# A change to a kernel

A Trainium2 kernel in Tile for eight cores. Each change is traced through the code before it is run; then its result is given, and at the end why.

## The inputs

From the reference program:

~~~python
D_MODEL = 1024
BATCH = 1
SEQ = 256
DEPTH = 2
HEAD_DIM = 64
MIX_WIDTH = D_MODEL
DIFF_WIDTH = MIX_WIDTH // 2
MOBA_WIDTH = MIX_WIDTH - DIFF_WIDTH
DIFF_HEADS = DIFF_WIDTH // (2 * HEAD_DIM)
DIFF_V_DIM = 2 * HEAD_DIM
MOBA_HEADS = MOBA_WIDTH // HEAD_DIM
PROJ_WIDTH = 3 * DIFF_WIDTH + 3 * MOBA_WIDTH
N_BIAS_HEADS = DIFF_HEADS + MOBA_HEADS
D_FF = ((8 * D_MODEL // 3 + 127) // 128) * 128
CONV_WIDTH = 3
DIFF_Q_BLOCK = 128
MOBA_BLOCK = 256
MOBA_TOPK = 3
MOBA_Q_CHUNK = 64
REL_BUCKETS = 32
REL_MAX_EXACT = REL_BUCKETS // 2
REL_MAX_DISTANCE = 1024
NORM_EPS = 1e-6
kernel_name = "hymba_diffattn_moba_convffn_trunk"
_drawn_inputs = setup_float32
def setup_float32(seed: int = 0) -> dict:
    key = jax.random.key(0)
    ks = jax.random.split(key, 14)
    f32 = jnp.float32
    nrm = lambda k, s: jax.random.normal(k, s, f32)
    resid = (2 * DEPTH) ** -0.5
    return {
        'x': nrm(ks[0], (BATCH, SEQ, D_MODEL)),
        'ln_attn_g': 1.0 + 0.02 * nrm(ks[1], (DEPTH, D_MODEL)),
        'w_in': nrm(ks[2], (DEPTH, D_MODEL, PROJ_WIDTH)) * D_MODEL ** -0.5,
        'qk_norm_g': 1.0 + 0.02 * nrm(ks[3], (DEPTH, 4, HEAD_DIM)),
        'diff_lambda': 0.1 * nrm(ks[4], (DEPTH, 4, HEAD_DIM)),
        'diff_subln_g': 1.0 + 0.02 * nrm(ks[5], (DEPTH, DIFF_V_DIM)),
        'w_out': nrm(ks[6], (DEPTH, MIX_WIDTH, D_MODEL)) * MIX_WIDTH ** -0.5 * resid,
        'ln_ffn_g': 1.0 + 0.02 * nrm(ks[7], (DEPTH, D_MODEL)),
        'w_up': nrm(ks[8], (DEPTH, D_MODEL, 2 * D_FF)) * D_MODEL ** -0.5,
        'conv_w': nrm(ks[9], (DEPTH, CONV_WIDTH, 2 * D_FF)) * CONV_WIDTH ** -0.5,
        'conv_b': 0.02 * nrm(ks[10], (DEPTH, 2 * D_FF)),
        'w_down': nrm(ks[11], (DEPTH, D_FF, D_MODEL)) * D_FF ** -0.5 * resid,
        'rel_bias': 0.5 * nrm(ks[12], (REL_BUCKETS, N_BIAS_HEADS)),
    }
def setup_float32(seed=0):
    import zlib
    import numpy as np
    out = dict(_drawn_inputs(seed))
    spreads = {}
    factors = {'ln_attn_g': 4.034,
     'qk_norm_g': 5.848,
     'diff_subln_g': 7.175,
     'ln_ffn_g': 4.862,
     'conv_b': 4.899}
    for name, (base, spread) in spreads.items():
        noise = np.random.default_rng([zlib.crc32(name.encode()), seed]).standard_normal(out[name].shape)
        drawn = base * np.exp(spread * noise) if base else spread * noise
        out[name] = __import__('jax').numpy.asarray(drawn.astype(out[name].dtype))
    for name, factor in factors.items():
        out[name] = (out[name] * factor).astype(out[name].dtype)
    return out
def setup_inputs():
    return {k: jnp.asarray(v).astype(jnp.bfloat16) for k, v in setup_float32(0).items()}
~~~

## The kernel

This version passes the check below.

~~~python
import math
import numpy as np
import ml_dtypes
import concourse.bass as bass
import concourse.tile as tile
from concourse import mybir
BF = mybir.dt.bfloat16
FP = mybir.dt.float16
F32 = mybir.dt.float32
AF = mybir.ActivationFunctionType
OP = mybir.AluOpType
AX = mybir.AxisListType
EPS = 1e-6
NEG = -1.0e30
MT = [(0, 128), (128, 128), (256, 96)]
def input_shard_spec():
    c8 = ("core_a", "core_b", "hbm")
    return {"w_out": (None, None, c8), "w_down": (None, c8, None)}
def _bucket(n):
    n = np.maximum(n, 0)
    nf = np.maximum(n, 16).astype(np.float32)
    large = 16 + (np.log(nf / np.float32(16)) / np.float32(math.log(1024 / 16)) * np.float32(16)).astype(np.int32)
    large = np.minimum(large, 31)
    return np.where(n < 16, n, large)
def _consts():
    c = np.zeros((128, 640), np.float32)
    c[:, 0:128] = np.eye(128)
    c[0:64, 128:192] = 1.0 / 64
    c[64:128, 192:256] = 1.0 / 64
    c[:, 256:384] = 1.0 / 1024
    c[:, 384:512] = 1.0 / 128
    c[:, 512:640] = np.fliplr(np.eye(128))
    e = np.zeros((33, 384), np.float32)
    for j in range(384):
        dist = 255 - j
        if dist >= 0:
            e[int(_bucket(np.array([dist]))[0]), j] = 1.0
        else:
            e[32, j] = NEG
    f = np.zeros((2, 128, 264), np.float32)
    f[0, :, 0:256] = 1.0
    f[1, :, 0:64] = 1.0
    f[1, :, 192:256] = 1.0
    f[0, :, 256], f[0, :, 257], f[0, :, 258] = 1.0, -0.5, 0.0
    f[1, :, 256], f[1, :, 257], f[1, :, 258] = 0.0, 0.0, 1.0
    return c.astype(ml_dtypes.bfloat16), e.astype(ml_dtypes.bfloat16), f.astype(ml_dtypes.bfloat16)
def kernel(tc, ins, outs):
    nc = tc.nc
    x_in, w_in, w_out, w_up, w_down = ins["x"], ins["w_in"], ins["w_out"], ins["w_up"], ins["w_down"]
    out = outs[0]
    V, A, T, G = nc.vector, nc.scalar, nc.tensor, nc.gpsimd
    np_c, np_e, np_f = _consts()
    c_dram = nc.inline_tensor(np_c, "consts_a")
    e_dram = nc.inline_tensor(np_e, "consts_e")
    f_dram = nc.inline_tensor(np_f, "consts_f")
    pid = nc.sync.partition_id()
    c4 = pid % 4
    g4 = pid // 4
    cbase = c4 * 128 + g4 * 1536
    apid = nc.scalar.partition_id()
    ac4, ag4 = apid % 4, apid // 4
    gpid = nc.gpsimd.partition_id()
    gg4 = gpid // 4
    scr = nc.dram_tensor("bias_scr", [2, 384], BF)
    LAM0 = [0.8 - 0.6 * math.exp(-0.3 * i) for i in range(2)]
    with tc.sbuf_pool(name="sb", bufs=1) as P, tc.psum_pool(name="ps", bufs=8) as PS, tc.sbuf_pool(name="wk", bufs=2) as W:
        A.preload_act_table_set("natural_log_exp_and_others")
        def ps(shape, dtype=F32):
            return PS.tile(shape, dtype, name="ps", tag="ps")
        def wt(shape, dtype, name):
            return W.tile(shape, dtype, name=name, tag=name)
        def bc(ap, axis, n):
            shp = list(ap.shape)
            if axis == 1:
                return ap.rearrange("p (o t) -> p o t", o=1).to_broadcast([shp[0], n, shp[1]])
            return ap.rearrange("p (t o) -> p t o", o=1).to_broadcast([shp[0], shp[1], n])
        D, DA, DG = nc.sync.dma_start, nc.scalar.dma_start, nc.gpsimd.dma_start
        xtok = P.tile([128, 2, 1024], BF, name="xtok")
        xsl = P.tile([128, 2, 128], BF, name="xsl")
        win = [P.tile([128, 3, 8, 128], BF, name=f"win{l}") for l in range(2)]
        wo = [P.tile([128, 8, 128], BF, name=f"wo{l}") for l in range(2)]
        wup = [P.tile([128, 8, 2, 352], BF, name=f"wup{l}") for l in range(2)]
        wdn = [P.tile([128, 3, 1024], BF, name=f"wdn{l}") for l in range(2)]
        cst = P.tile([128, 640], BF, name="cst")
        fcs = P.tile([128, 264], BF, name="fcs")
        rows = P.tile([64, 128], BF, name="rows")
        rowg = P.tile([16, 128], BF, name="rowg")
        lamr = P.tile([128, 2, 4, 64], BF, name="lamr")
        esel = P.tile([33, 384], BF, name="esel")
        relb = P.tile([32, 4], BF, name="relb")
        cw = P.tile([16, 352], BF, name="cw")
        cb = P.tile([1, 2, 2, 352], BF, name="cb")
        bsel = P.tile([33, 2], BF, name="bsel")
        bias = P.tile([128, 2, 256], BF, name="bias")
        ident, blk64, on1k, on128, flip = (cst[:, 128 * i:128 * i + 128] for i in range(5))
        def load_win(l, s):
            return D(out=win[l][:, s], in_=w_in[l, :, bass.ds(cbase + 512 * s, 128)].rearrange("(t p) c -> p t c", p=128))
        def load_wo(l):
            return D(out=wo[l][:], in_=w_out[l].rearrange("(t p) c -> p t c", p=128))
        def load_up(l, g, hf):
            return D(out=wup[l][:, 4 * hf:4 * hf + 4, g, :], in_=w_up[l, 512 * hf:512 * hf + 512, bass.ds(pid * 352 + 2816 * g, 352)].rearrange("(t p) c -> p t c", p=128))
        def load_dn(l, t):
            o, n = MT[t]
            return D(out=wdn[l][0:n, t, :], in_=w_down[l, o:o + n])
        V.memset(rows[:], 0.0)
        V.memset(cw[:], 0.0)
        V.memset(bsel[32:33, :], 1.0)
        epsb = P.tile([128, 1], F32, name="epsb")
        V.memset(epsb[:], EPS)
        eps2 = P.tile([128, 1], F32, name="eps2")
        V.memset(eps2[:], EPS * EPS)
        eps8 = P.tile([8, 128], F32, name="eps8")
        V.memset(eps8[:], EPS)
        one8 = P.tile([8, 128], F32, name="one8")
        V.memset(one8[:], 1.0)
        ones = P.tile([1, 128], BF, name="ones")
        V.memset(ones[:], 1.0)
        ub = [P.tile([128, 2, 258], FP, name=f"ub{t}") for t in range(3)]
        for t in range(3):
            V.memset(ub[t][:, :, 0:2], 0.0)
        D(out=xtok[:, 0], in_=x_in[0, 0:128])
        D(out=cst[:], in_=c_dram[:, :])
        D(out=rowg[:], in_=ins["ln_attn_g"].rearrange("l (k p) -> (l k) p", p=128))
        DA(out=relb[:, 0:1], in_=ins["rel_bias"][:, bass.ds(ac4, 1)])
        DA(out=relb[:, 1:3], in_=ins["rel_bias"][:, bass.ds(ac4 * 2 + 4, 2)])
        DA(out=fcs[:], in_=f_dram[bass.ds(ag4, 1)].rearrange("o p f -> (o p) f"))
        DA(out=esel[:], in_=e_dram[:, :])
        D(out=xtok[:, 1], in_=x_in[0, 128:256])
        for s in (1, 0, 2):
            load_win(0, s)
        for l in range(2):
            for d in range(2):
                DG(out=rows[32 + 2 * l:34 + 2 * l, 64 * d:64 * d + 64], in_=ins["qk_norm_g"][l, bass.ds(gg4 * 2, 2), :])
        DG(out=lamr[:], in_=ins["diff_lambda"][:, :, :].partition_broadcast(128))
        DG(out=rows[40:42, :], in_=ins["diff_subln_g"][:, :])
        for g in range(2):
            DG(out=cw[8 * g:8 * g + 6, :], in_=ins["conv_w"][:, :, bass.ds(gpid * 352 + 2816 * g, 352)].rearrange("l j c -> (l j) c"))
            DG(out=cb[:, :, g, :], in_=ins["conv_b"][:, bass.ds(gpid * 352 + 2816 * g, 352)].rearrange("(o l) c -> o l c", o=1))
        DG(out=xsl[:], in_=x_in[0, :, bass.ds(gpid * 128, 128)].rearrange("(a p) c -> p a c", p=128))
        DG(out=rows[0:2, :], in_=ins["ln_attn_g"][:, bass.ds(gpid * 128, 128)])
        DG(out=rows[2:4, :], in_=ins["ln_ffn_g"][:, bass.ds(gpid * 128, 128)])
        yT = [[P.tile([128, 8, 128], FP, name=f"yT{l}{a}") for a in range(2)] for l in range(2)]
        x2T = [[P.tile([128, 8, 128], BF, name=f"x2T{l}{a}") for a in range(2)] for l in range(2)]
        st2 = [[P.tile([8, 128], F32, name=f"st2{l}{a}") for a in range(2)] for l in range(2)]
        rb = [[P.tile([128, 8, 128], BF, name=f"rb{l}{a}") for a in range(2)] for l in range(2)]
        x3T = [P.tile([128, 8, 128], BF, name=f"x3T{a}") for a in range(2)]
        st3 = [P.tile([8, 128], F32, name=f"st3{a}") for a in range(2)]
        oall = [P.tile([128, 1024], BF, name=f"oall{a}") for a in range(2)]
        shared = sum(yT, []) + sum(x2T, []) + sum(st2, []) + sum(rb, []) + x3T + st3 + oall
        idf = P.tile([128, 128], FP, name="idf")
        gA = P.tile([128, 16], F32, name="gA")
        gT = P.tile([128, 48], F32, name="gT")
        flg = P.tile([128, 8], F32, name="flg")
        fd, nh, fm = flg[:, 0:1], flg[:, 1:2], flg[:, 2:3]
        gqk = P.tile([128, 2], F32, name="gqk")
        cf = P.tile([128, 2], F32, name="cf")
        subg = P.tile([128, 2], F32, name="subg")
        dg = P.tile([128, 2, 2, 3, 3, 128], BF, name="dg")
        cwT = P.tile([128, 3, 16], F32, name="cwT")
        vmask = fcs[:, 0:256].rearrange("p (m e) -> p m e", m=2)
        kn = [P.tile([128, 256], FP, name=f"kn{l}") for l in range(2)]
        vm = [P.tile([128, 2, 2, 128], FP, name=f"vm{l}") for l in range(2)]
        xg0 = [P.tile([128, 8, 128], FP, name=f"xg0{a}") for a in range(2)]
        gate_on = {}
        def hold(name, ins_):
            gate_on[name] = ins_.ins
        def after(dma, name):
            tc.add_manual_dep(dma.ins, gate_on[name].name, mybir.DependencyInfo(mybir.DependencyClass.Sync, mybir.DependencyReason.DATA), reason="load pacing")
        with tc.collective(replica_groups=[list(range(8))], shared_outs=[t[:] for t in shared], sems=len(shared)) as cc, tc.manual_schedule(engines={mybir.EngineType.PE, mybir.EngineType.Activation, mybir.EngineType.DVE, mybir.EngineType.Pool, mybir.EngineType.SP}):
            sems = list(cc.sems)
            def exchange(dst, src, pattern, rearr=False):
                s = sems.pop(0)
                if rearr:
                    n = cc.remote_dma_broadcast_einops(dst, src, remote_sem=s, rearrange=pattern)
                else:
                    n = cc.remote_dma_broadcast_einops(dst, src, remote_sem=s, repeat=pattern)
                cc.wait_inc(s, n, acquire=[dst])
            def setup_bias():
                V.tensor_copy(idf[:], ident)
                tr = ps([128, 16], BF)
                T.transpose(tr[:], rowg[:], ident[0:16, 0:16])
                V.tensor_copy(gA[:], tr[:])
                V.tensor_copy(flg[:], fcs[:, 256:264])
                bt = P.tile([32, 2], F32, name="bt")
                V.tensor_scalar(bt[:], relb[:, 1:3], flg[0:32, 2:3], None, op0=OP.mult)
                for i in range(2):
                    V.scalar_tensor_tensor(bsel[0:32, i:i + 1], relb[:, 0:1], flg[0:32, 0:1], bt[:, i:i + 1], op0=OP.mult, op1=OP.add)
                bv = ps([2, 384])
                T.matmul(bv[:], lhsT=bsel[:], rhs=esel[:], start=True, stop=True)
                bvs = P.tile([2, 384], BF, name="bvs")
                V.tensor_copy(bvs[:], bv[:])
                D(out=scr[:, :], in_=bvs[:])
                s_ap = scr[:, :]
                D(out=bias[:], in_=bass.AP(s_ap.tensor, s_ap.offset, [[1, 128], [384, 2], [1, 256]]))
            def setup_params():
                trb = ps([128, 48], BF)
                T.transpose(trb[:], rows[0:48, :], ident[0:48, 0:48])
                V.tensor_copy(gT[:], trb[:])
                for l in range(2):
                    V.scalar_tensor_tensor(gqk[:, l:l + 1], gT[:, 32 + 2 * l:33 + 2 * l], 0.125, gT[:, 33 + 2 * l:34 + 2 * l], op0=OP.mult, op1=OP.mult)
            def setup_lam():
                lp = P.tile([128, 2, 2, 64], F32, name="lp")
                V.tensor_tensor(lp[:], lamr[:, :, 0::2, :], lamr[:, :, 1::2, :], op=OP.mult)
                ls = P.tile([128, 4], F32, name="ls")
                V.tensor_reduce(ls[:], lp[:].rearrange("p l i d -> p (l i) d"), axis=AX.X, op=OP.add)
                le = P.tile([128, 4], F32, name="le")
                A.activation(le[:], ls[:], AF.Exp)
                for l in range(2):
                    V.scalar_tensor_tensor(cf[:, l:l + 1], le[:, 2 * l + 1:2 * l + 2], -LAM0[l], le[:, 2 * l:2 * l + 1], op0=OP.add, op1=OP.subtract)
                    V.scalar_tensor_tensor(cf[:, l:l + 1], cf[:, l:l + 1], fd, fm, op0=OP.mult, op1=OP.add)
                    V.tensor_scalar(subg[:, l:l + 1], gT[:, 40 + l:41 + l], 1.0 - LAM0[l], None, op0=OP.mult)
                    V.scalar_tensor_tensor(subg[:, l:l + 1], subg[:, l:l + 1], fd, fm, op0=OP.mult, op1=OP.add)
            def setup_conv():
                for t, (o, n) in enumerate(MT):
                    tr2 = ps([128, 16], BF)
                    T.transpose(tr2[0:n, :], cw[:, o:o + n], ident[0:16, 0:16])
                    V.tensor_copy(cwT[0:n, t, :], tr2[0:n, :])
            def conv_diag(l, t, eng):
                o, n = MT[t]
                for g in range(2):
                    for j in range(3):
                        c = 8 * g + 3 * l + j
                        eng.tensor_scalar(dg[0:n, l, g, t, j, 0:n], ident[0:n, 0:n], cwT[0:n, t, c:c + 1], 1.0, op0=OP.mult, op1=OP.mult)
            def norm_in(a):
                htok = wt([128, 1024], FP, f"htok{a}")
                ssq = wt([128, 1], F32, f"ssq{a}")
                A.activation(htok[:], xtok[:, a, :], AF.Square, accum_out=ssq[:])
                lnx = wt([128, 1], F32, f"lnx{a}")
                A.activation(lnx[:], ssq[:], AF.Ln, scale=1.0 / 1024, bias=epsb[:])
                rx = wt([128, 1], F32, f"rx{a}")
                A.activation(rx[:], lnx[:], AF.Exp, scale=-0.5)
                yield 1.8
                V.tensor_scalar(htok[:], xtok[:, a, :], rx[:], None, op0=OP.mult)
                yield 0.4
                for hf in range(2):
                    tp = ps([128, 4, 128], FP)
                    for k in range(4):
                        T.transpose(tp[:, k, :], htok[:, (4 * hf + k) * 128:(4 * hf + k + 1) * 128], idf[:])
                    V.tensor_tensor(xg0[a][:, 4 * hf:4 * hf + 4, :], tp[:], bc(gA[:, 4 * hf:4 * hf + 4], 2, 128), op=OP.mult)
                    yield 0.6
            def attn(l, a):
                nk = a + 1
                tok = slice(128 * a, 128 * a + 128)
                wi = win[l]
                xT = xg0[a] if l == 0 else x3T[a]
                pkq = ps([128, 2, 128])
                for i, s in enumerate((1, 0)):
                    for k in range(8):
                        mm = T.matmul(pkq[:, i, :], lhsT=wi[:, s, k, :], rhs=xT[:, k, :], start=k == 0, stop=k == 7)
                        if i == 0 and k == 0:
                            hold(f"attn{l}{a}", mm)
                yield 0.9
                ksq = wt([128, 2, 128], FP if l == 0 else BF, f"ksq{l}{a}")
                A.activation(ksq[:], pkq[:], AF.Square)
                pv = ps([128, 128])
                for k in range(8):
                    T.matmul(pv[:], lhsT=xT[:, k, :], rhs=wi[:, 2, k, :], start=k == 0, stop=k == 7)
                yield 0.5
                pn_ = ps([128, 2, 128])
                if l:
                    mt = ps([128, 1])
                    T.matmul(mt[:], lhsT=st3[a][:], rhs=one8[:, 0:1], start=True, stop=True)
                    T.matmul(pn_[:], lhsT=eps8[:], rhs=bc(st3[a][:], 1, 2), start=True, stop=False)
                T.matmul(pn_[:], lhsT=blk64, rhs=ksq[:], start=l == 0, stop=True)
                if l == 0:
                    V.tensor_tensor(vm[l][:, a], bc(pv[:], 1, 2), vmask, op=OP.mult)
                yield 0.3
                rkq = wt([128, 2, 128], F32, f"rkq{a}")
                A.activation(rkq[:], pn_[:], AF.Ln, bias=(eps2 if l else epsb)[:])
                if l:
                    rt = wt([128, 2], F32, f"rt{a}")
                    A.activation(rt[:, 0:1], mt[:], AF.Ln, bias=epsb[:])
                yield 0.6
                A.activation(rkq[:], rkq[:], AF.Exp, scale=-0.5)
                if l:
                    A.activation(rt[:, 1:2], rt[:, 0:1], AF.Exp, scale=-0.5)
                yield 0.55
                V.tensor_tensor(kn[l][:, tok], pkq[:, 0, :], rkq[:, 0, :], op=OP.mult)
                qn = wt([128, 128], FP, f"qn{a}")
                V.scalar_tensor_tensor(qn[:], pkq[:, 1, :], gqk[:, l:l + 1], rkq[:, 1, :], op0=OP.mult, op1=OP.mult)
                scs = []
                for m in range(2):
                    sc = ps([128, 128 * nk])
                    T.matmul(sc[:], lhsT=flip, rhs=bias[:, m, 128 * (1 - a):256], start=True, stop=False)
                    scs.append(sc)
                yield 0.6
                for m in range(2):
                    T.matmul(scs[m][:], lhsT=qn[64 * m:64 * m + 64, :], rhs=kn[l][64 * m:64 * m + 64, 0:128 * nk], start=False, stop=True)
                yield 0.25
                if l:
                    V.scalar_tensor_tensor(vm[l][:, a], bc(pv[:], 1, 2), rt[:, 1:2], vmask, op0=OP.mult, op1=OP.mult)
                pes, sms = [], []
                for m in range(2):
                    nmx = wt([128, 1], F32, f"nmx{m}{a}")
                    V.tensor_reduce(nmx[:], scs[m][:], axis=AX.X, op=OP.max, negate=True)
                    yield 0.3
                    pe = wt([128, 128 * nk], FP, f"pe{m}{a}")
                    sm = wt([128, 1], F32, f"sm{m}{a}")
                    A.activation(pe[:], scs[m][:], AF.Exp, bias=nmx[:], accum_out=sm[:])
                    pes.append(pe)
                    sms.append(sm)
                yield 0.35
                pts = []
                for m in range(2):
                    rec = wt([128, 1], F32, f"rec{m}{a}")
                    V.reciprocal(rec[:], sms[m][:])
                    pn = wt([128, 128 * nk], FP, f"pn{m}{a}")
                    if m == 0:
                        V.tensor_scalar(pn[:], pes[m][:], rec[:], None, op0=OP.mult)
                    else:
                        V.tensor_scalar(pn[:], pes[m][:], rec[:], cf[:, l:l + 1], op0=OP.mult, op1=OP.mult)
                    yield 0.25
                    tp = ps([128, nk, 128], FP)
                    for kt in range(nk):
                        T.transpose(tp[:, kt, :], pn[:, kt * 128:(kt + 1) * 128], idf[:])
                    pt = wt([128, nk, 128], FP, f"pt{m}{a}")
                    pts.append((pt, tp))
                for m in range(2):
                    yield 0.2
                    if m == 0:
                        V.tensor_copy(pts[m][0][:], pts[m][1][:])
                    else:
                        A.copy(pts[m][0][:], pts[m][1][:])
                yield 0.3
                py = ps([128, 128])
                for m in range(2):
                    for kt in range(nk):
                        T.matmul(py[:], lhsT=vm[l][:, kt, m, :], rhs=pts[m][0][:, kt, :], start=m + kt == 0, stop=m == 1 and kt == nk - 1)
                yield 0.3
                ysq = wt([128, 128], BF, f"ysq{a}")
                A.activation(ysq[:], py[:], AF.Square)
                yield 0.35
                pyn = ps([128, 128])
                T.matmul(pyn[:], lhsT=on128, rhs=ysq[:], start=True, stop=True)
                yield 0.2
                ry = wt([128, 128], F32, f"ry{a}")
                A.activation(ry[:], pyn[:], AF.Ln, bias=epsb[:])
                yield 0.35
                A.activation(ry[:], ry[:], AF.Exp, scale=nh)
                yield 0.4
                ys = wt([128, 128], FP, f"ys{a}")
                V.scalar_tensor_tensor(ys[:], py[:], subg[:, l:l + 1], ry[:], op0=OP.mult, op1=OP.mult)
                yield 0.3
                exchange(yT[l][a][:], ys[:], "R p f -> S p R f")
                yield 1.7
            resid = {}
            def send_x(px, gcol, xdst, sdst, key):
                xs = wt([128, 128], BF, f"xs{key[-1]}")
                V.tensor_scalar(xs[:], px[:], gT[:, gcol:gcol + 1], None, op0=OP.mult)
                sq = wt([128, 128], BF, f"sq{key[-1]}")
                A.activation(sq[:], px[:], AF.Square)
                yield 0.3
                exchange(xdst, xs[:], "R p f -> S p R f")
                pst = ps([1, 128])
                T.matmul(pst[:], lhsT=on1k[:, 0:1], rhs=sq[:], start=True, stop=True)
                yield 0.2
                srow = wt([1, 128], F32, f"srow{key[-1]}")
                V.tensor_copy(srow[:], pst[:])
                yield 0.25
                exchange(sdst, srow[:], "R p f -> S (R p) f")
                hi = P.tile([128, 128], BF, name=f"hi{key}")
                lo = P.tile([128, 128], BF, name=f"lo{key}")
                A.copy(hi[:], px[:])
                yield 0.4
                V.tensor_tensor(lo[:], px[:], hi[:], op=OP.subtract)
                resid[key] = (hi, lo)
            def proj(l, a):
                px = ps([128, 128])
                if l == 0:
                    T.matmul(px[:], lhsT=xsl[:, a, :], rhs=ident, start=True, stop=False)
                else:
                    for i in range(2):
                        T.matmul(px[:], lhsT=ident, rhs=resid[f"m{a}"][i][:], start=i == 0, stop=False)
                for h in range(8):
                    mm = T.matmul(px[:], lhsT=wo[l][:, h, :], rhs=yT[l][a][:, h, :], start=False, stop=h == 7)
                    if h == 0:
                        hold(f"proj{l}{a}", mm)
                yield 0.55
                yield from send_x(px, 2 + l, x2T[l][a][:], st2[l][a][:], f"p{l}{a}")
                yield 0.9
            def ffn(l, a):
                xT = x2T[l][a]
                act = wt([128, 3, 128], BF, f"act{a}")
                lo = 2 + 128 * a
                pus, pcs = [], []
                rr = wt([128, 128], F32, f"rr{a}")
                def silu(t):
                    n = MT[t][1]
                    pc = pcs[t]
                    ee = wt([128, 128], F32, f"ee{a}")
                    A.activation(ee[0:n], pc[0:n, 0, :], AF.Exp, scale=-1.0)
                    yield 0.35
                    e1 = wt([128, 128], F32, f"e1{a}")
                    V.tensor_scalar(e1[0:n], ee[0:n], 1.0e18, 1.0, op0=OP.min, op1=OP.add)
                    yield 0.2
                    A.activation(ee[0:n], e1[0:n], AF.Ln)
                    yield 0.35
                    A.activation(e1[0:n], ee[0:n], AF.Exp, scale=-1.0)
                    yield 0.35
                    ag = wt([128, 128], F32, f"ag{a}")
                    V.tensor_tensor(ag[0:n], pc[0:n, 0, :], e1[0:n], op=OP.mult)
                    V.tensor_tensor(act[0:n, t, :], pc[0:n, 1, :], ag[0:n], op=OP.mult)
                def conv(t):
                    o, n = MT[t]
                    V.tensor_tensor(ub[t][0:n, :, lo:lo + 128], pus[t][0:n], bc(rr[0:n], 1, 2), op=OP.mult)
                    yield 0.35
                    pc = ps([128, 2, 128])
                    pcs.append(pc)
                    for g in range(2):
                        T.matmul(pc[0:n, g, :], lhsT=cb[:, l, g, o:o + n], rhs=ones[:], start=True, stop=False)
                        for j in range(3):
                            T.matmul(pc[0:n, g, :], lhsT=dg[0:n, l, g, t, j, 0:n], rhs=ub[t][0:n, g, 128 * a + j:128 * a + j + 128], start=False, stop=j == 2)
                def up(t):
                    o, n = MT[t]
                    pu = ps([128, 2, 128])
                    pus.append(pu)
                    for g in range(2):
                        for k in range(8):
                            mm = T.matmul(pu[0:n, g, :], lhsT=wup[l][:, k, g, o:o + n], rhs=xT[:, k, :], start=k == 0, stop=k == 7)
                            if t == 0 and g == 0 and k == 0:
                                hold(f"ffn{l}{a}", mm)
                up(0)
                yield 0.4
                pst = ps([128, 128])
                T.matmul(pst[:], lhsT=one8[:], rhs=st2[l][a][:], start=True, stop=True)
                yield 0.5
                A.activation(rr[:], pst[:], AF.Ln, bias=epsb[:])
                yield 0.4
                up(1)
                A.activation(rr[:], rr[:], AF.Exp, scale=-0.5)
                yield 0.35
                yield from conv(0)
                up(2)
                yield 0.5
                yield from conv(1)
                yield 0.1
                yield from silu(0)
                yield from conv(2)
                yield from silu(1)
                yield from silu(2)
                yield 0.35
                part = wt([128, 8, 128], BF, f"part{a}")
                for i in range(4):
                    pd = ps([128, 2, 128])
                    for m in range(2):
                        mm = 2 * i + m
                        for t, (o, n) in enumerate(MT):
                            T.matmul(pd[:, m, :], lhsT=wdn[l][0:n, t, mm * 128:(mm + 1) * 128], rhs=act[0:n, t, :], start=t == 0, stop=t == 2)
                    yield 0.35
                    if i % 2 == 0:
                        A.copy(part[:, 2 * i:2 * i + 2, :], pd[:])
                    else:
                        V.tensor_copy(part[:, 2 * i:2 * i + 2, :], pd[:])
                yield 0.4
                exchange(rb[l][a][:], part[:], "R p S f -> S p R f", rearr=True)
                yield 1.7
            def merge(l, a):
                hi, lo = resid[f"p{l}{a}"]
                pr = ps([128, 128])
                if l == 0:
                    T.matmul(pr[:], lhsT=ident, rhs=hi[:], start=True, stop=False)
                    T.matmul(pr[:], lhsT=ident, rhs=lo[:], start=False, stop=False)
                    for r in range(8):
                        mm = T.matmul(pr[:], lhsT=ident, rhs=rb[l][a][:, r, :], start=False, stop=r == 7)
                        if r == 0:
                            hold(f"merge{l}{a}", mm)
                    yield 0.55
                    yield from send_x(pr, 1, x3T[a][:], st3[a][:], f"m{a}")
                    yield 0.9
                else:
                    T.matmul(pr[:], lhsT=hi[:], rhs=ident, start=True, stop=False)
                    T.matmul(pr[:], lhsT=lo[:], rhs=ident, start=False, stop=False)
                    for r in range(8):
                        T.matmul(pr[:], lhsT=rb[l][a][:, r, :], rhs=ident, start=False, stop=r == 7)
                    yield 0.55
                    os_ = wt([128, 128], BF, f"os{a}")
                    V.tensor_copy(os_[:], pr[:])
                    yield 0.3
                    exchange(oall[a][:], os_[:], "R p f -> S p (R f)")
                    yield 1.7
                    D(out=out[0, 128 * a:128 * a + 128, :], in_=oall[a][:])
                    yield 0.1
            def stream(a):
                for l in range(2):
                    yield from attn(l, a)
                    yield from proj(l, a)
                    yield from ffn(l, a)
                    if l == 0 and a == 1:
                        pass
                    yield from merge(l, a)
            def need(name):
                while name not in gate_on:
                    yield 0.3
            def background():
                setup_params()
                yield 1.0
                setup_conv()
                for t in range(3):
                    conv_diag(0, t, G)
                yield 1.0
                setup_lam()
                load_wo(0)
                for hf in range(2):
                    for g in range(2):
                        load_up(0, g, hf)
                yield 3.0
                for t in range(3):
                    conv_diag(1, t, G)
                for t in range(3):
                    load_dn(0, t)
                yield from need("proj00")
                for s in (1, 0, 2):
                    after(load_win(1, s), "proj00")
                yield from need("ffn00")
                after(load_wo(1), "ffn00")
                yield from need("ffn01")
                for hf in range(2):
                    after(load_up(1, 0, hf), "ffn01")
                yield from need("merge01")
                for hf in range(2):
                    after(load_up(1, 1, hf), "merge01")
                yield from need("attn11")
                for t in range(3):
                    after(load_dn(1, t), "attn11")
            def run(*streams):
                clock = [[t0, i, s] for i, (t0, s) in enumerate(streams)]
                while clock:
                    c = min(clock)
                    try:
                        c[0] += next(c[2])
                    except StopIteration:
                        clock.remove(c)
            setup_bias()
            def head_stream(a):
                yield from norm_in(a)
                yield from stream(a)
            run((0.0, head_stream(0)), (1.2, head_stream(1)), (2.5, background()))
~~~

## The check

Each version is built for the chip and then run in the instruction-level simulator with its race detector on. The run must end, and the outputs must be finite and agree with the reference within bounds. A version can fail by a data race, a semaphore race, a deadlock, NaN or inf, wrong values, a read of memory that it has not written, or a refusal by the build. The simulator fills memory that was never written with NaN and refuses most reads of bytes that still belong to an earlier tile. Tile gives a tile its slot at its first write; tiles of one tag take their slots in the order in which the code first writes them, while other ready work may be reordered; a deadlock over slots is found when the kernel is built.

## Change 1, to the kernel above

~~~diff
--- before.py
+++ after.py
@@ -63,7 +63,7 @@
     gg4 = gpid // 4
     scr = nc.dram_tensor("bias_scr", [2, 384], BF)
     LAM0 = [0.8 - 0.6 * math.exp(-0.3 * i) for i in range(2)]
-    with tc.sbuf_pool(name="sb", bufs=1) as P, tc.psum_pool(name="ps", bufs=8) as PS, tc.sbuf_pool(name="wk", bufs=2) as W:
+    with tc.sbuf_pool(name="sb", bufs=1) as P, tc.psum_pool(name="ps", bufs=7) as PS, tc.psum_pool(name="pw", bufs=1) as PW, tc.sbuf_pool(name="wk", bufs=2) as W:
         A.preload_act_table_set("natural_log_exp_and_others")
         def ps(shape, dtype=F32):
             return PS.tile(shape, dtype, name="ps", tag="ps")
@@ -85,6 +85,7 @@
         fcs = P.tile([128, 264], BF, name="fcs")
         rows = P.tile([64, 128], BF, name="rows")
         rowg = P.tile([16, 128], BF, name="rowg")
+        rows2 = P.tile([16, 128], BF, name="rows2")
         lamr = P.tile([128, 2, 4, 64], BF, name="lamr")
         esel = P.tile([33, 384], BF, name="esel")
         relb = P.tile([32, 4], BF, name="relb")
@@ -103,15 +104,19 @@
             o, n = MT[t]
             return D(out=wdn[l][0:n, t, :], in_=w_down[l, o:o + n])
         V.memset(rows[:], 0.0)
+        V.memset(rows2[:], 0.0)
         V.memset(cw[:], 0.0)
         V.memset(bsel[32:33, :], 1.0)
         epsb = P.tile([128, 1], F32, name="epsb")
         V.memset(epsb[:], EPS)
         eps2 = P.tile([128, 1], F32, name="eps2")
         V.memset(eps2[:], EPS * EPS)
-        eps8 = P.tile([8, 128], F32, name="eps8")
-        V.memset(eps8[:], EPS)
-        one8 = P.tile([8, 128], F32, name="one8")
+        epsf = P.tile([8, 128], F32, name="epsf")
+        V.memset(epsf[:], EPS)
+        eps8 = P.tile([8, 2, 128], BF, name="eps8")
+        V.tensor_copy(eps8[:, 0, :], epsf[:])
+        V.tensor_tensor(eps8[:, 1, :], epsf[:], eps8[:, 0, :], op=OP.subtract)
+        one8 = P.tile([8, 128], BF, name="one8")
         V.memset(one8[:], 1.0)
         ones = P.tile([1, 128], BF, name="ones")
         V.memset(ones[:], 1.0)
@@ -128,23 +133,23 @@
         D(out=xtok[:, 1], in_=x_in[0, 128:256])
         for s in (1, 0, 2):
             load_win(0, s)
-        for l in range(2):
-            for d in range(2):
-                DG(out=rows[32 + 2 * l:34 + 2 * l, 64 * d:64 * d + 64], in_=ins["qk_norm_g"][l, bass.ds(gg4 * 2, 2), :])
+        for d in range(2):
+            DG(out=rows[32:40, 64 * d:64 * d + 64], in_=ins["qk_norm_g"].rearrange("l i d -> (l i) d"))
+        for g in range(2):
+            DG(out=cw[8 * g:8 * g + 6, :], in_=ins["conv_w"][:, :, bass.ds(gpid * 352 + 2816 * g, 352)].rearrange("l j c -> (l j) c"))
         DG(out=lamr[:], in_=ins["diff_lambda"][:, :, :].partition_broadcast(128))
         DG(out=rows[40:42, :], in_=ins["diff_subln_g"][:, :])
+        DG(out=xsl[:], in_=x_in[0, :, bass.ds(gpid * 128, 128)].rearrange("(a p) c -> p a c", p=128))
+        DG(out=rows2[0:2, :], in_=ins["ln_attn_g"][:, bass.ds(gpid * 128, 128)])
+        DG(out=rows2[2:4, :], in_=ins["ln_ffn_g"][:, bass.ds(gpid * 128, 128)])
         for g in range(2):
-            DG(out=cw[8 * g:8 * g + 6, :], in_=ins["conv_w"][:, :, bass.ds(gpid * 352 + 2816 * g, 352)].rearrange("l j c -> (l j) c"))
             DG(out=cb[:, :, g, :], in_=ins["conv_b"][:, bass.ds(gpid * 352 + 2816 * g, 352)].rearrange("(o l) c -> o l c", o=1))
-        DG(out=xsl[:], in_=x_in[0, :, bass.ds(gpid * 128, 128)].rearrange("(a p) c -> p a c", p=128))
-        DG(out=rows[0:2, :], in_=ins["ln_attn_g"][:, bass.ds(gpid * 128, 128)])
-        DG(out=rows[2:4, :], in_=ins["ln_ffn_g"][:, bass.ds(gpid * 128, 128)])
         yT = [[P.tile([128, 8, 128], FP, name=f"yT{l}{a}") for a in range(2)] for l in range(2)]
         x2T = [[P.tile([128, 8, 128], BF, name=f"x2T{l}{a}") for a in range(2)] for l in range(2)]
-        st2 = [[P.tile([8, 128], F32, name=f"st2{l}{a}") for a in range(2)] for l in range(2)]
+        st2 = [[P.tile([8, 128], BF, name=f"st2{l}{a}") for a in range(2)] for l in range(2)]
         rb = [[P.tile([128, 8, 128], BF, name=f"rb{l}{a}") for a in range(2)] for l in range(2)]
         x3T = [P.tile([128, 8, 128], BF, name=f"x3T{a}") for a in range(2)]
-        st3 = [P.tile([8, 128], F32, name=f"st3{a}") for a in range(2)]
+        st3 = [P.tile([8, 128], BF, name=f"st3{a}") for a in range(2)]
         oall = [P.tile([128, 1024], BF, name=f"oall{a}") for a in range(2)]
         shared = sum(yT, []) + sum(x2T, []) + sum(st2, []) + sum(rb, []) + x3T + st3 + oall
         idf = P.tile([128, 128], FP, name="idf")
@@ -192,35 +197,51 @@
                 D(out=scr[:, :], in_=bvs[:])
                 s_ap = scr[:, :]
                 D(out=bias[:], in_=bass.AP(s_ap.tensor, s_ap.offset, [[1, 128], [384, 2], [1, 256]]))
-            def setup_params():
-                trb = ps([128, 48], BF)
-                T.transpose(trb[:], rows[0:48, :], ident[0:48, 0:48])
-                V.tensor_copy(gT[:], trb[:])
+            def setup_qk():
+                trb = ps([128, 32], BF)
+                T.transpose(trb[:], rows[32:64, :], ident[32:64, 32:64])
+                V.tensor_copy(gT[:, 0:32], trb[:])
+                yield 0.2
+                gg = P.tile([128, 4], F32, name="gg")
+                for i in range(4):
+                    V.scalar_tensor_tensor(gg[:, i:i + 1], gT[:, 2 * i:2 * i + 1], 0.125, gT[:, 2 * i + 1:2 * i + 2], op0=OP.mult, op1=OP.mult)
                 for l in range(2):
-                    V.scalar_tensor_tensor(gqk[:, l:l + 1], gT[:, 32 + 2 * l:33 + 2 * l], 0.125, gT[:, 33 + 2 * l:34 + 2 * l], op0=OP.mult, op1=OP.mult)
+                    V.tensor_scalar(gg[:, 2 * l + 1:2 * l + 2], gg[:, 2 * l + 1:2 * l + 2], fm, None, op0=OP.mult)
+                    V.scalar_tensor_tensor(gqk[:, l:l + 1], gg[:, 2 * l:2 * l + 1], fd, gg[:, 2 * l + 1:2 * l + 2], op0=OP.mult, op1=OP.add)
             def setup_lam():
                 lp = P.tile([128, 2, 2, 64], F32, name="lp")
                 V.tensor_tensor(lp[:], lamr[:, :, 0::2, :], lamr[:, :, 1::2, :], op=OP.mult)
+                yield 0.4
                 ls = P.tile([128, 4], F32, name="ls")
                 V.tensor_reduce(ls[:], lp[:].rearrange("p l i d -> p (l i) d"), axis=AX.X, op=OP.add)
+                yield 0.4
                 le = P.tile([128, 4], F32, name="le")
                 A.activation(le[:], ls[:], AF.Exp)
+                yield 0.3
                 for l in range(2):
                     V.scalar_tensor_tensor(cf[:, l:l + 1], le[:, 2 * l + 1:2 * l + 2], -LAM0[l], le[:, 2 * l:2 * l + 1], op0=OP.add, op1=OP.subtract)
                     V.scalar_tensor_tensor(cf[:, l:l + 1], cf[:, l:l + 1], fd, fm, op0=OP.mult, op1=OP.add)
-                    V.tensor_scalar(subg[:, l:l + 1], gT[:, 40 + l:41 + l], 1.0 - LAM0[l], None, op0=OP.mult)
+            def setup_out():
+                trb = ps([128, 48], BF)
+                T.transpose(trb[:, 0:32], rows[32:64, :], ident[32:64, 32:64])
+                T.transpose(trb[:, 32:48], rows2[:], ident[0:16, 0:16])
+                V.tensor_copy(gT[:], trb[:])
+                yield 0.2
+                for l in range(2):
+                    V.tensor_scalar(subg[:, l:l + 1], gT[:, 8 + l:9 + l], 1.0 - LAM0[l], None, op0=OP.mult)
                     V.scalar_tensor_tensor(subg[:, l:l + 1], subg[:, l:l + 1], fd, fm, op0=OP.mult, op1=OP.add)
             def setup_conv():
                 for t, (o, n) in enumerate(MT):
                     tr2 = ps([128, 16], BF)
                     T.transpose(tr2[0:n, :], cw[:, o:o + n], ident[0:16, 0:16])
                     V.tensor_copy(cwT[0:n, t, :], tr2[0:n, :])
-            def conv_diag(l, t, eng):
+            def conv_diag(l, t):
                 o, n = MT[t]
                 for g in range(2):
                     for j in range(3):
                         c = 8 * g + 3 * l + j
-                        eng.tensor_scalar(dg[0:n, l, g, t, j, 0:n], ident[0:n, 0:n], cwT[0:n, t, c:c + 1], 1.0, op0=OP.mult, op1=OP.mult)
+                        V.tensor_scalar(dg[0:n, l, g, t, j, 0:n], ident[0:n, 0:n], cwT[0:n, t, c:c + 1], None, op0=OP.mult)
+                    yield 0.4
             def norm_in(a):
                 htok = wt([128, 1024], FP, f"htok{a}")
                 ssq = wt([128, 1], F32, f"ssq{a}")
@@ -259,8 +280,10 @@
                 pn_ = ps([128, 2, 128])
                 if l:
                     mt = ps([128, 1])
-                    T.matmul(mt[:], lhsT=st3[a][:], rhs=one8[:, 0:1], start=True, stop=True)
-                    T.matmul(pn_[:], lhsT=eps8[:], rhs=bc(st3[a][:], 1, 2), start=True, stop=False)
+                    mm = T.matmul(mt[:], lhsT=st3[a][:], rhs=one8[:, 0:1], start=True, stop=True)
+                    hold(f"stat3{a}", mm)
+                    for i in range(2):
+                        T.matmul(pn_[:], lhsT=eps8[:, i, :], rhs=bc(st3[a][:], 1, 2), start=i == 0, stop=False)
                 T.matmul(pn_[:], lhsT=blk64, rhs=ksq[:], start=l == 0, stop=True)
                 if l == 0:
                     V.tensor_tensor(vm[l][:, a], bc(pv[:], 1, 2), vmask, op=OP.mult)
@@ -354,7 +377,7 @@
                 pst = ps([1, 128])
                 T.matmul(pst[:], lhsT=on1k[:, 0:1], rhs=sq[:], start=True, stop=True)
                 yield 0.2
-                srow = wt([1, 128], F32, f"srow{key[-1]}")
+                srow = wt([1, 128], BF, f"srow{key[-1]}")
                 V.tensor_copy(srow[:], pst[:])
                 yield 0.25
                 exchange(sdst, srow[:], "R p f -> S (R p) f")
@@ -376,7 +399,7 @@
                     if h == 0:
                         hold(f"proj{l}{a}", mm)
                 yield 0.55
-                yield from send_x(px, 2 + l, x2T[l][a][:], st2[l][a][:], f"p{l}{a}")
+                yield from send_x(px, 34 + l, x2T[l][a][:], st2[l][a][:], f"p{l}{a}")
                 yield 0.9
             def ffn(l, a):
                 xT = x2T[l][a]
@@ -422,7 +445,8 @@
                 up(0)
                 yield 0.4
                 pst = ps([128, 128])
-                T.matmul(pst[:], lhsT=one8[:], rhs=st2[l][a][:], start=True, stop=True)
+                mm = T.matmul(pst[:], lhsT=one8[:], rhs=st2[l][a][:], start=True, stop=True)
+                hold(f"stat2{l}{a}", mm)
                 yield 0.5
                 A.activation(rr[:], pst[:], AF.Ln, bias=epsb[:])
                 yield 0.4
@@ -465,7 +489,7 @@
                         if r == 0:
                             hold(f"merge{l}{a}", mm)
                     yield 0.55
-                    yield from send_x(pr, 1, x3T[a][:], st3[a][:], f"m{a}")
+                    yield from send_x(pr, 33, x3T[a][:], st3[a][:], f"m{a}")
                     yield 0.9
                 else:
                     T.matmul(pr[:], lhsT=hi[:], rhs=ident, start=True, stop=False)
@@ -491,37 +515,37 @@
             def need(name):
                 while name not in gate_on:
                     yield 0.3
-            def background():
-                setup_params()
-                yield 1.0
+            def setup():
+                yield from setup_qk()
+                yield 0.3
                 setup_conv()
+                yield 0.2
+                yield from conv_diag(0, 0)
+                yield from setup_lam()
+                yield from conv_diag(0, 1)
+                yield from conv_diag(0, 2)
+                yield from setup_out()
+                yield 2.0
                 for t in range(3):
-                    conv_diag(0, t, G)
-                yield 1.0
-                setup_lam()
+                    yield from conv_diag(1, t)
+            def loads():
                 load_wo(0)
                 for hf in range(2):
                     for g in range(2):
                         load_up(0, g, hf)
-                yield 3.0
-                for t in range(3):
-                    conv_diag(1, t, G)
                 for t in range(3):
                     load_dn(0, t)
-                yield from need("proj00")
+                yield from need("stat201")
                 for s in (1, 0, 2):
-                    after(load_win(1, s), "proj00")
-                yield from need("ffn00")
-                after(load_wo(1), "ffn00")
-                yield from need("ffn01")
+                    after(load_win(1, s), "stat201")
+                after(load_wo(1), "stat201")
+                yield from need("stat31")
                 for hf in range(2):
-                    after(load_up(1, 0, hf), "ffn01")
-                yield from need("merge01")
-                for hf in range(2):
-                    after(load_up(1, 1, hf), "merge01")
-                yield from need("attn11")
+                    for g in range(2):
+                        after(load_up(1, g, hf), "stat31")
+                yield from need("stat211")
                 for t in range(3):
-                    after(load_dn(1, t), "attn11")
+                    after(load_dn(1, t), "stat211")
             def run(*streams):
                 clock = [[t0, i, s] for i, (t0, s) in enumerate(streams)]
                 while clock:
@@ -531,7 +555,8 @@
                     except StopIteration:
                         clock.remove(c)
             setup_bias()
+            T_SETUP, T_LOADS = 3.0, 6.0
             def head_stream(a):
                 yield from norm_in(a)
                 yield from stream(a)
-            run((0.0, head_stream(0)), (1.2, head_stream(1)), (2.5, background()))
+            run((0.0, head_stream(0)), (1.2, head_stream(1)), (T_SETUP, setup()), (T_LOADS, loads()))
~~~

### Trace

1. Diff inventory, in order.
 - Pools: tag `ps` drops from 8 to 7 slots; pool `pw` (1 buffer) is opened, and no printed line draws a tile from it.
 - New `rows2` [16,128], memset to zero. `eps8` becomes bf16 [8,2,128], built from `epsf`; `one8` becomes bf16.
 - Gathers: `rows[32:40]` takes all eight `qk_norm_g` rows; the layer-norm rows move to `rows2[0:4]`.
 - `st2`, `st3` and `srow` become bf16.
 - `setup_params` splits into `setup_qk` and `setup_out`. `gT` is renumbered, and `gcol` becomes 34+l and 33.
 - `conv_diag` runs on Vector with yields; `setup_lam` gains yields.
 - The `eps8` matmul becomes two; holds `stat3*` and `stat2**` are added.
 - `background` becomes `setup` at 3.0 and `loads` at 6.0, with new gates.

2. Do 7 PSUM slots suffice? Attention at l=1 holds the most: `pkq`, `pv`, `mt`, `pn_`, four tiles. Stream 1 trails by 1.2. On a clock started at stream 0's attention, stream 1 writes `mt` and `pn_` at 1.2+1.4=2.6 and reads them at 2.9. Stream 0 reaches the scores at 0.9+0.5+0.3+0.6+0.55=2.85; `pkq` has had its last read, so it holds `pv`, `sc`, `sc`. The sum is 4+3=7. The seventh first write finds six live tiles, and every release it could need was issued earlier. In the FFN `pu` and `pc` overlap to at most three per stream. At l=0 there is no `mt`, and `pv` is read early, which leaves room for setup's brief tiles. Seven is exactly enough. Banks: 7 of 8.

3. Constants: `eps8[:,0]` is EPS rounded to bf16 and `eps8[:,1]` the remainder, so their sum is closer to EPS than one bf16 value. The pair runs with `start=i == 0`, then `blk64` closes with `start=l == 0`, false at l=1: one group, one clear. `lhsT=eps8[:, i, :]` is [8,128] against bf16 `st3`. Both operands are bf16 and legal.

4. Does bf16 `srow` spoil values? Each core's mean share is rounded by at most about 0.4%, eight shares are summed in fp32, and the inverse root halves the error. Source, exchange destination and `st2`/`st3` now agree in dtype. The error is small beside the bf16 activations.

5. Column numbering. `rows[32:64]` transposes to columns 0..31: qk row 4l+i at column 4l+i, subln at 8 and 9. `gg[i]` multiplies columns 2i and 2i+1, so i=0 is l=0 items 0,1 and i=3 is l=1 items 2,3. `gqk[l]` is `gg[2l]*fd + gg[2l+1]*fm`; with f[0] giving fd=1, fm=0, group 0 takes items 0,1, as `gg4*2` did. `rows2` lands at columns 32..47: ln_attn at 32,33 and ln_ffn at 34,35. `34 + l` and `33` match, and subg's `8 + l` matches.

6. Are all these bytes written before their first read in issue order? `rows[42:64]` and `rows2[4:16]` come from memsets. `gqk` is issued at 3.2, read at 3.4+2.85=6.25. `cf` is issued at 5.6, read at about 8.3. Layer-0 `dg` ends at 6.8, `setup_out` runs at 7.2 and 7.4, `subg` is read at about 10.85, and layer-1 `dg` ends before 11.8. The first `proj` is at 12.85 and the first FFN at 15.45. None is late.

7. Gates. `stat201` is set in stream 1 near 17.05; the win1 loads follow, before `attn(1,0)` at about 28.95. `stat31` is set near 31.5, and `wup1` is first read near 41. `stat211` is set near 42.6, and `wdn1` is first read near 48.4. Each load waits on a matmul already issued, so nothing circles; every tile is loaded ahead of its reader.

8. `setup_qk`'s transpose: `rows[32:64, :]` with `ident[32:64, 32:64]`. Both start at partition 32, the block is an identity, and the output is [128,32] bf16 in its own tile. Legal, in row tile 32.

9. `setup_out` puts two transposes into one tile: `T.transpose(trb[:, 0:32], rows[32:64, :], ...)`, then `T.transpose(trb[:, 32:48], rows2[:], ident[0:16, 0:16])`. `trb` is [128,48] bf16, 96 bytes, one bank. Could the second clear harm the first? A transpose overwrites and nothing accumulates here; both counts, 32 and 16, are even, so words pair properly.

10. Are the two writes ordered in time? The first contracts over partitions 32..63, array row tile 32; the second over 0..15, row tile 0. Those row groups are disjoint, so the array can run both at once. Both outputs cover all 128 partitions of the same bank, hence the same four quadrants. The Trainium skill's PSUM page says different row tiles cannot access one PSUM bank at the same time, that software must synchronise them, and that such writes into one bank × quadrant were measured to raise a collision. Different columns do not help, since the rule is per bank × quadrant.

11. Does a wait separate them? Both are on TensorE, so they get queue order and no semaphore between them. The second may wait for `rows2`'s gathers, but that is a wait on DMA and not on the first transpose. If the gathers have landed by then, the two issue back to back. The TensorE page's in-order completion keeps start and end order; it does not prevent overlap, which is what its row tiling relies on.

12. Does older code already do this? Scores write a bank with `flip` (K=128, all row groups), then with a 64-row tile: overlapping groups. `cb` (row 0) and `dg` (from row 0) overlap too, as do `eps8` and `blk64`. The old parameter transpose was a single instruction over `rows[0:48]`. Only `setup_out` pairs disjoint row tiles in one bank.

13. Weighing: slots, columns, gates and precision close. The remaining fault is the unordered pair of writes into `trb`'s bank, present on every core. A PSUM bank conflict is the likeliest first failure. The doubt is whether the detector models row tiles; if it does not, the version should pass, its tightest count being seven live PSUM tiles.

Verdict before the run: it fails with a data race (chance of passing: 36 in 100).

### Result

The version failed with a data race.

~~~text
concourse.bass_interp.WorkerRaceCondition: Worker process crashed during simulation: 1 (exit code 1), 2 (exit code 1), 3 (exit code 1), 4 (exit code 1), 5 (exit code 1), 6 (exit code 1), 7 (exit code 1), 8 (exit code 1)
Worker 1 raised bass_rust.PsumBankConflict: PSUM bank conflict (core 0): PE WRITE(ps_413) and the earlier PE WRITE(ps_413) both use PSUM bank 0, partitions 0-31, and nothing orders them: the earlier instruction is PE instruction #154 and engine PE is only synchronized with PE instructions through #142. PSUM collision: two Tensor Engine matmuls from different row tiles (stationary operands at SBUF partitions 32 and 0, tiling mode 32x128) write the same PSUM bank quadrant (partitions 0-127 and 0-127) without ordering. The PE array runs different row tiles of one tiling mode concurrently; on trn2 [cut]
Prior Instruction I-414 :  PE Matmult out=[dt.bfloat16@ps_413_set:[[48, 128], [1, 32]]] in=[dt.bfloat16@cst_123_set+20512:[[640, 32], [1, 32]], dt.bfloat16@rows_125_set+4096:[[128, 32], [1, 128]]] start_tensor_calc=True stop_tensor_calc=True is_transpose=True tile_size=(32, 128) tile_position=(32, 0) ldweights=False  layer=timed_kernel
Current Instruction I-415 :  PE Matmult out=[dt.bfloat16@ps_413_set+32:[[48, 128], [1, 16]]] in=[dt.bfloat16@cst_123_set:[[640, 16], [1, 16]], dt.bfloat16@rows2_127_set:[[128, 16], [1, 128]]] start_tensor_calc=True stop_tensor_calc=True is_transpose=True tile_size=(32, 128) tile_position=(0, 0) ldweights=False  update:S[PE_88]+=3 layer=timed_kernel
Prior Instruction Traceback:
File "kernel.py", line 562, in kernel
run((0.0, head_stream(0)), (1.2, head_stream(1)), (T_SETUP, setup()), (T_LOADS, loads()))
File "kernel.py", line 554, in run
c[0] += next(c[2])
File "kernel.py", line 527, in setup
yield from setup_out()
~~~

## Trying a fix

Step 10 found it: I-414 (`rows`, `tile_position=(32, 0)`) and I-415 (`rows2`, `(0, 0)`) both write `ps_413`, bank 0. `setup_qk` already put I-414's columns into `gT`; dropping the repeated transpose leaves one row tile without another slot.

~~~diff
--- before.py
+++ after.py
@@ -223,8 +223,7 @@
                     V.scalar_tensor_tensor(cf[:, l:l + 1], cf[:, l:l + 1], fd, fm, op0=OP.mult, op1=OP.add)
             def setup_out():
-                trb = ps([128, 48], BF)
-                T.transpose(trb[:, 0:32], rows[32:64, :], ident[32:64, 32:64])
-                T.transpose(trb[:, 32:48], rows2[:], ident[0:16, 0:16])
-                V.tensor_copy(gT[:], trb[:])
+                trb = ps([128, 16], BF)
+                T.transpose(trb[:], rows2[:], ident[0:16, 0:16])
+                V.tensor_copy(gT[:, 32:48], trb[:])
                 yield 0.2
                 for l in range(2):
~~~

One TensorE write remains in this tile's bank, and its reader precedes the slot's reuse. All gathers into `rows` are issued before `setup_qk`, so `gT[:, 8:10]` already holds the subln rows, and no later line rewrites them. The slot count and its order stay as built. The remaining risk is a second fault behind the first, in the load gates or the bf16 statistics; both counts look sound, so passing is likely. Chance of passing: 82 in 100.

The patched version passed the check.

The run confirms that one TensorE write into `trb` removes the conflict and that `gT[:, 8:10]` from `setup_qk` serves `subg`; the patched version was not run on a chip. The patch cures the fault. It gives up only a repeated transpose and copy, adds no slot, and keeps the split. The `rows2` transpose could instead have had a PSUM tile of its own; that was not tried.

## Why change 1 failed

The deciding rule is on the Trainium skill's PSUM page: different row tiles may not access one PSUM bank at the same time, and software must keep them apart. Queue order on TensorE does not. Before the change a single transpose of `rows[0:48, :]` made all these columns, so there was no pair to order. A chip would likely be harmed too: that page measured error 1004 at four or more fp32 columns per matmul, and silently wrong sums at one or two. This bf16 transpose pair was not run on a chip.

The trace in hindsight. The forecast was right, and steps 9 to 11 decided it. The result settles step 13's open doubt, "whether the detector models row tiles": it does. The patched version keeps seven `ps` slots, the bf16 `st2`/`st3`, the two `eps8` matmuls and the new gates, and it passed, so the closings of steps 3, 4 and 7 hold in the simulator. For step 2 the pass shows that seven slots are enough; fewer were not tried. The chance of 36 was too generous for a hazard whose rule the PSUM page states. No second fault showed.

To carry over. When two transposes or matmuls write the same PSUM bank in the same 32-partition quadrant, as when one is split into two, compare the partitions that their operands span: if these fall in disjoint row tiles of one tiling mode, queue order on TensorE does not separate the writes, even to disjoint columns.
